# A change to a kernel

A Trainium2 kernel in Tile. Each change is traced through the code before it is run; then its result is given, and at the end why.

## The inputs

From the reference program:

~~~python
D_MODEL = 1024
BATCH = 1
SEQ = 256
DEPTH = 1
D_CONV = D_MODEL // 2
D_POOL = D_MODEL // 2
D_SC = D_MODEL // 2
CONV_A_K = 31
SC_K = 3
POOL_WINDOWS = (2, 4, 8, 16)
N_POOL_GROUPS = len(POOL_WINDOWS)
POOL_GROUP_DIM = D_POOL // N_POOL_GROUPS
POOL_OUT_DIM = D_MODEL // N_POOL_GROUPS
MAX_WINDOW = max(POOL_WINDOWS)
N_BRANCH = 3
PROJ_SPLITS = (D_CONV, 2 * D_CONV, 2 * D_CONV + D_POOL, 2 * D_CONV + D_POOL + D_SC,
               2 * D_CONV + D_POOL + 2 * D_SC, 2 * D_CONV + D_POOL + 3 * D_SC)
D_IN_PROJ = 2 * D_CONV + D_POOL + 3 * D_SC + N_BRANCH * D_MODEL
N_MEM = 256
XATTN_HEADS = 4
XATTN_HEAD_DIM = D_MODEL // XATTN_HEADS
MOE_GROUPS = 4
EXPERTS_PER_GROUP = 4
N_EXPERTS = MOE_GROUPS * EXPERTS_PER_GROUP
EXPERT_TOP_K = 2
D_EXPERT = D_MODEL // 4
EPS = 1e-6
DEPTH_2 = 2
N_MIXERS = 2
N_NSA_LAYERS = (DEPTH_2 + 1) // 2
N_DIFF_LAYERS = DEPTH_2 // 2
HEAD_DIM = 64
ROPE_DIM = HEAD_DIM // 4
ROPE_THETA = 500000.0
NSA_HEADS = D_MODEL // HEAD_DIM
def setup_inputs(seed=0):
    out = dict(first_inputs(seed))
    for name, value in second_inputs(seed + 1).items():
        if name != "x":
            out[name + "_2"] = value
    return out
def setup_inputs(seed=0):
    import zlib
    import numpy as np
    out = dict(_drawn_inputs(seed))
    spreads = {}
    factors = {'ln_a_g': 2.955,
     'ln_a_b': 2.871,
     'pool_scale': 4.573,
     'norm_x_g': 8.0,
     'norm_mem_g': 4.842,
     'b_rg': 8.0,
     'b_re': 8.0,
     'norm_f_g': 3.289,
     'ln_mix_g_2': 8.0,
     'ln_mlp_g_2': 2.886,
     'b_ada_2': 2.696,
     'nsa_b_gate_2': 8.0,
     'nsa_q_gain_2': 8.0,
     'nsa_k_gain_2': 8.0,
     'nsa_pe_k_2': 8.0,
     'nsa_pe_v_2': 3.385,
     'diff_q_gain_2': 8.0,
     'diff_k_gain_2': 8.0,
     'diff_lk1_2': 3.752,
     'diff_lq2_2': 8.0,
     'diff_lk2_2': 8.0,
     'diff_subln_g_2': 172.739}
    for name, (base, spread) in spreads.items():
        noise = np.random.default_rng([zlib.crc32(name.encode()), seed]).standard_normal(out[name].shape)
        drawn = base * np.exp(spread * noise) if base else spread * noise
        out[name] = __import__('jax').numpy.asarray(drawn.astype(out[name].dtype))
    for name, factor in factors.items():
        out[name] = (out[name] * factor).astype(out[name].dtype)
    return out
~~~

## The kernel

This version passes the check below. Parts that the changes do not touch are left out, as marked.

~~~python
import math
from contextlib import ExitStack
import numpy as np
import concourse.bass as bass
import concourse.tile as tile
from concourse import mybir
from concourse._compat import with_exitstack
from concourse.masks import make_identity
F32 = mybir.dt.float32
F32R = mybir.dt.float32r
BF = mybir.dt.bfloat16
I32 = mybir.dt.int32
AF = mybir.ActivationFunctionType
OP = mybir.AluOpType
AX = mybir.AxisListType
P = 128
S = 256
D = 1024
# ... lines 19 to 33 stand in the diff
    nc = tc.nc
    V, SC, G, T = nc.vector, nc.scalar, nc.gpsimd, nc.tensor
    cp = ctx.enter_context(tc.tile_pool(name="consts", bufs=1))
    wr = ctx.enter_context(tc.tile_pool(name="wraw", bufs=6))
    wh = ctx.enter_context(tc.tile_pool(name="whl", bufs=6))
    act = ctx.enter_context(tc.tile_pool(name="act", bufs=2))
    sm = ctx.enter_context(tc.tile_pool(name="small", bufs=4))
    dp = ctx.enter_context(tc.tile_pool(name="dram", bufs=1, space=bass.MemoryType.DRAM))
    pa = ctx.enter_context(tc.tile_pool(name="psum_ada", bufs=1, space=bass.MemoryType.PSUM, reuse_waits="tile"))
    psum = {}
    KIND = {"fm": "mm", "tm": "mm", "s0": "mm", "s1": "mm", "gu": "mm", "logits": "mm", "cmp": "mm",
            "ada": "ada", "ss": "ss", "o": "acc", "mo": "acc", "py": "acc"}
    def phase(**n):
        end_phase()
        psum["st"] = ExitStack()
        psum["pool"] = psum["st"].enter_context(tc.tile_pool(name="psum", bufs=1, space=bass.MemoryType.PSUM, reuse_waits="tile"))
# ... lines 50 to 54 left out
    def bank(name="ax"):
        tag = KIND.get(name, "ax")
        if tag == "ada":
            return pa.tile([P, 512], F32, name=name)
        if tag not in psum["n"]:
            tag = "acc" if tag == "ss" else "mm"
        return psum["pool"].tile([P, 512], F32, tag=tag, name=name, bufs=psum["n"][tag])
    def bcast_row(ap1d, n):
        return bass.AP(tensor=ap1d.tensor, offset=ap1d.offset, ap=[[0, P], [1, n]])
    fence = {}
    last = {}
    def behind(e, ins):
        if e in fence:
            tc.add_manual_dep(ins.ins, fence[e].ins.name, NOSYNC, reason="behind the norm")
        return ins
    def wfetch(parts, raw=None):
        raw = wr.tile([P, CH], F32, tag="raw", name="raw") if raw is None else raw
        for view, src in parts:
            last["w"] = nc.sync.dma_start(view(raw), src)
        return raw
    def wsplit(raw, n):
        hi = wh.tile([P, CH], F32R, tag="whi", name="whi")
        lo = wh.tile([P, CH], F32R, tag="wlo", name="wlo")
        behind("A", SC.activation(hi[:, :n], raw[:, :n], AF.Copy))
        last["lo"] = behind("V", V.tensor_tensor(lo[:, :n], raw[:, :n], hi[:, :n].bitcast(F32), op=OP.subtract))
        return hi, lo
    def wload(parts, n):
        return wsplit(wfetch(parts), n)
    class wmat:
# ... lines 84 to 96 left out
        def load(self, n=None):
            w2d, K, c0, cols = self.src
            while len(self.res) < K and n != 0:
                if not self.raws:
                    self.fetch(1)
                hl = wsplit(self.raws.pop(0), self.nk * cols)
# ... lines 103 to 108 left out
    def mm_fm(ps, w, x, xk, c, first, last, ncol=P, **kw):
# ... lines 110 to 113 left out
    def mm_tm(ps, xT, xk, t0, w, first, last):
        xh, xl = xT
        T.matmul(ps, xh[:, xk, t0:t0 + P], w[0], start=first, stop=False)
        T.matmul(ps, xh[:, xk, t0:t0 + P], w[1], start=False, stop=False)
        return T.matmul(ps, xl[:, xk, t0:t0 + P], w[0], start=False, stop=last)
    def fm_block(w2d, K, c0, x, w=None, first=False):
        w = w.load() if w else wmat(w2d, K, c0, 256)
        ps = bank("fm")
# ... lines 122 to 132 left out
    def tm_steps(w2d, c0, xT, emit, cols=512, w=None):
        w = w.load() if w else wmat(w2d, KD, c0, cols)
        for t in range(2):
            ps = bank("tm")
            for k in range(KD):
                fence["T"] = mm_tm(ps[:, :cols], xT, k, t * P, w[k], k == 0, k == KD - 1)
            tick()
            later(emit(t, ps))
            yield
    def tm_block(*a, **kw):
# ... lines 143 to 149 stand in the diff
        if next(gen, pending) is not pending:
            pending.append(gen)
# ... lines 152 to 159 left out
        live, gens, r = [], list(gens), 0
# ... lines 161 to 169 left out
                "V": V.tensor_tensor(lo, src, hi.bitcast(F32), op=OP.subtract)}
# ... lines 171 to 179 left out
    def newton(ss, y, h, t, scale, add=EPS, p=P):
        ln(t, ss, bias=epsc[:p, {EPS: 0, EPS * EPS: 1}[add]], scale=scale)
        V.tensor_scalar(h, ss, -0.5 * scale, -0.5 * add, op0=OP.mult, op1=OP.add)
        SC.activation(y, t, AF.Exp, scale=-0.5)
        V.tensor_tensor(t, y, y, op=OP.mult)
        V.tensor_tensor(t, t, h, op=OP.mult)
        V.scalar_tensor_tensor(y, t, 1.5, y, op0=OP.add, op1=OP.mult)
# ... lines 187 to 205 left out
    def rstd(ss, add=EPS):
# ... lines 207 to 209 left out
    class norm:
        def __init__(self, gA, gB=None, at=0):
            self.gA, self.gB = gA, gB
            self.ss = bank("ss")
            self.hT = act_pair("hT", at)
        def squares(self, c):
            xs = xT[:, 2 * c:2 * c + 2, :]
            sq = act.tile([P, 2, S], F32, tag="qs", name="qs", bufs=1) if c == 0 else nt("sq")
            if c < 3:
                SC.activation(sq, xs, AF.Square)
            else:
                for f in range(2):
                    SC.activation(sq[:, f, :], xs[:, f, :], AF.Square)
            yield
            if c == 0:
                self.qs = sq
            elif c < 3:
                V.tensor_tensor(self.qs, self.qs, sq, op=OP.add)
            if c >= 2:
                for f in range(2):
                    fence["T"] = T.matmul(self.ss[:, :S], ones, (sq if c == 3 else self.qs)[:, f, :],
                                          start=c == 2 and f == 0, stop=c == 3 and f == 1)
        def finish(self, add=EPS):
            for e in "AV":
                fence.pop(e, None)
            r = rstd(self.ss[:, :S], add)
            hi, lo = self.hT
            for k0, n in ((0, 1), (1, 1), (2, 2), (4, 2), (6, 2)):
                ks = slice(k0, k0 + n)
                h = nt("h")[:, :n, :]
                V.tensor_tensor(h, xT[:, ks, :], bc(r.unsqueeze(1), [n, S]), op=OP.mult)
                for f in range(n):
                    k = k0 + f
                    if self.gB is not None and k % 4 == 3:
                        V.tensor_scalar(h[:, f, :], h[:, f, :], self.gA[:, k:k + 1], self.gB[:, k:k + 1],
                                        op0=OP.mult, op1=OP.add)
                    elif self.gB is None:
                        SC.activation(h[:, f, :], h[:, f, :], AF.Copy, scale=self.gA[:, k:k + 1])
                    else:
                        SC.activation(h[:, f, :], h[:, f, :], AF.Identity, scale=self.gA[:, k:k + 1],
                                      bias=self.gB[:, k:k + 1])
                fence.update(hilo(hi[:, ks, :], lo[:, ks, :], h))
            return self.hT
    def resid(c, ps, gate=None, nx=None):
# ... lines 254 to 263 left out
    def to_fm(h, aT, t, g):
        hi, lo = aT
# ... lines 266 to 275 left out
    def out_first(aT, w, k1, k0=0, ps=None):
        ps = ps or bank("fm")
# ... lines 278 to 282 left out
    def out_proj(aT, w2d, nx, gate=None, ws=(), ps0=None, res=None):
# ... lines 284 to 300 left out
    def bc(a, shape):
        return a.to_broadcast([P] + shape)
# ... lines 303 to 305 left out
    G.iota(jp, pattern=[[1, P]], base=0, channel_multiplier=-1, allow_small_or_imprecise_dtypes=True)
# ... lines 307 to 310 left out
    cond = cp.tile([P, KD], F32, name="cond")
# ... lines 312 to 317 left out
        ps = bank()
# ... lines 319 to 325 left out
    ada_todo = [(i, s, kk) for i, s in ((0, SH1), (0, SC1), (0, G1), (0, SH2), (0, SC2), (0, G2), (1, SH1), (1, SC1),
                                        (1, SH2), (1, G1), (1, SC2), (1, G2)) for kk in range(KD)]
    ada_bank = pa.tile([P, 2, S], F32, name="ada")
    ada_ready = []
    ada_part = {}
    ada_done = []
    def ada_load(n, pool):
        for _ in range(n):
            if not ada_todo:
                return
            i, s, kk = ada_todo.pop(0)
            raw = pool.tile([P, D], F32, tag="ada", name="ada")
            behind("D", nc.sync.dma_start(raw, A["w_ada_2"][i, kk * P:(kk + 1) * P, s * D:(s + 1) * D]))
            ada_ready.append((i, s, kk, raw))
# ... lines 340 to 343 left out
    def ada_mm(n=1, pool=None):
        for _ in range(n):
            if not ada_ready:
                return
            i, s, kk, raw = ada_ready.pop(0)
            if kk == 0:
                ada_part.update(ps=ada_bank[:, len(ada_done) % 2, :], new=True, acc=None)
            if pool is not None:
                new = ada_part["acc"] is None
                if new:
                    ada_part["acc"] = pool.tile([P, D], F32, tag="adv", name="adv", bufs=1)
# ... lines 355 to 363 stand in the diff
                ada_part["new"] = False
            if kk == KD - 1:
                if ada_part["acc"] is not None:
                    ada_rows(ones[:, :32], ada_part["acc"], ada_part["new"], True)
                later(ada_end(i, s, ada_part["ps"]))
                ada_done.append((i, s))
# ... lines 370 to 382 left out
    def ada_step(n, pool, v=False):
        for _ in range(n):
            if not ada_ready:
                ada_load(1, pool)
            ada_mm(1, pool if v else None)
    def adaln(i, j, g):
        assert {(i, 3 * j + SH1), (i, 3 * j + SC1)} <= set(ada_read)
        m = modc[:, i, 24 * j:24 * j + 24]
        gA = cp.tile([P, KD], F32, name="gA")
        V.scalar_tensor_tensor(gA, m[:, 8:16], 1.0, g, op0=OP.add, op1=OP.mult)
        return gA, m[:, 0:8]
# ... lines 394 to 396 left out
    with tc.tile_pool(name="kv", bufs=1, reuse_waits="tile") as kvp:
# ... lines 398 to 411 left out
        with tc.tile_pool(name="mix", bufs=1, reuse_waits="tile") as mx:
# ... lines 413 to 434 left out
            for c in range(4):
                ps = turned(hs, "hT", c)
                for f in range(2):
                    k = 2 * c + f
                    fence["A"] = SC.activation(hT[0][:, k, :], ps[:, f, :], AF.Copy, scale=c0_[:, k:k + 1])
                    fence["V"] = V.scalar_tensor_tensor(hT[1][:, k, :], ps[:, f, :], c0_[:, k:k + 1],
                                                        hT[0][:, k, :].bitcast(F32), op0=OP.mult, op1=OP.subtract)
            for c in range(4):
                V.tensor_copy(xT[:, 2 * c:2 * c + 2, :], turned(xr, "fm", c))
            w1 = wmat(win, KD, 512, 256)
# ... lines 445 to 451 stand in the diff
                norm_rows(m, m)
                to_fm(m, aM, t, g_mem)
# ... lines 454 to 464 left out
            kk = cp.tile([P, 2, 8], F32, name="kk")
# ... lines 466 to 482 left out
            rows = mx.tile([37, 512], F32, tag="sg", name="rows", bufs=4)
# ... lines 484 to 518 left out
                sg = mx.tile([P, 2, S], F32, tag="sg", name="sg", bufs=4)
# ... lines 520 to 531 left out
                sg = mx.tile([P, 2, S], F32, tag="sg", name="cx", bufs=4)
# ... lines 533 to 535 left out
                cv = mx.tile([P, 2, S], F32, tag="sg", name="cv", bufs=4)
# ... lines 537 to 564 left out
            aT = []
            def conv_norm():
                onesc = mx.tile([P, P], F32, tag="sg", name="onesc", bufs=4)
# ... lines 568 to 579 left out
                lt = mx.tile([P, 2, S], F32, tag="sg", name="lt", bufs=4)
# ... lines 581 to 589 left out
                aT.extend(mx.tile([P, 4, S], F32R, tag="acT" + c, name="aL" + c) for c in "hl")
                hilo(*aT, acv)
            mf = mx.tile([P, KD, S], F32, name="mf")
            for o in range(4):
                g1 = proj(16 + o)
                s1 = mx.tile([P, 2, S], F32, tag="sg", name="s1", bufs=4)
# ... lines 596 to 606 left out
                s2 = mx.tile([P, 2, S], F32, tag="sg", name="s2", bufs=4)
                SC.activation(s2, g2, AF.Sigmoid)
                ps = fm_block(A["w_c_out"][0], 4, 256 * o, cT)
                V.tensor_tensor(s2, ps, s2, op=OP.mult)
                V.tensor_tensor(mo, mo, s2, op=OP.add)
# ... lines 612 to 618 stand in the diff
                SC.activation(s0, proj(12 + o), AF.Sigmoid)
                s0s.append(s0)
            drain()
            for o in range(4):
                if o >= 2:
                    s0 = mx.tile([P, 2, S], F32, tag="sg", name="s0", bufs=4)
                    SC.activation(s0, proj(12 + o), AF.Sigmoid)
                    s0s.append(s0)
                s0 = s0s[o]
                ps = fm_block(A["w_a_out"][0], 4, 256 * o, aT)
                mo = mf[:, 2 * o:2 * o + 2, :]
                V.tensor_tensor(s0, ps, s0, op=OP.mult)
                V.tensor_tensor(mo, mo, s0, op=OP.add)
                hilo(mT[0][:, 2 * o:2 * o + 2, :], mT[1][:, 2 * o:2 * o + 2, :], mo)
# ... lines 633 to 639 stand in the diff
            wq = wmat(A["w_xq"][0], KD, 0, 256)
            drain()
# ... lines 642 to 648 stand in the diff
                qT = xp.tile([P, 2, S], F32, name="qT")
                SC.activation(qT, ps, AF.Copy)
# ... lines 651 to 656 left out
                mxs = sm.tile([P, 2], F32, tag="xm", name="xm")
# ... lines 658 to 660 left out
                E = xp.tile([P, 2, S], F32, name="E")
# ... lines 662 to 682 left out
                hilo(oT[0][:, 2 * h:2 * h + 2, :], oT[1][:, 2 * h:2 * h + 2, :],
                     ps.rearrange("p (f q) -> p f q", f=2))
            grow = xp.tile([P, D], F32, name="grow", bufs=1)
# ... lines 686 to 693 stand in the diff
            with nc.allow_non_contiguous_dma(reason="router weights"):
                nc.sync.dma_start(wrt[:, :, 0:4], A["w_rg"][0].rearrange("(k p) c -> p k c", p=P))
                nc.sync.dma_start(wrt[:, :, 4:20], A["w_re"][0].rearrange("(k p) c -> p k c", p=P))
            V.tensor_tensor(wrt, wrt, bc(g_ffn.unsqueeze(2), [KD, 32]), op=OP.mult)
# ... lines 698 to 700 left out
            xM = act.tile([P, 2, D], F32, tag="aTh", name="xM")
            lgb, ssb = bank("logits"), bank("ss")
            rq = {}
            def resid_r(c, ps, gate, nx):
# ... lines 705 to 725 left out
                elif c < 3:
                    V.tensor_tensor(rq["qs"], rq["qs"], sq, op=OP.add)
                if c >= 2:
                    for f in range(2):
                        fence["T"] = T.matmul(ssb[32:64, :S], ones[:, :32], (sq if c == 3 else rq["qs"])[:, f, :],
                                              start=c == 2 and f == 0, stop=c == 3 and f == 1)
                V.tensor_tensor(xM[:, :, 256 * c:256 * c + 256], pz.rearrange("p (t d) -> p t d", t=2),
# ... lines 733 to 738 stand in the diff
            SC.activation(lf[0:32, :], lgb[:32, :S], AF.Copy)
            V.tensor_copy(lf[32:64, :], ssb[32:64, :S])
            pl = bank()
            for t in range(2):
                fence["T"] = T.transpose(pl[:, 64 * t:64 * t + 64], lf[:, t * P:(t + 1) * P], ident[:64, :64])
            pl = pl[:, :128].rearrange("p (t c) -> p t c", t=2)
            rM = inv_rms(pl[:, :, 32], 2, 1.0 / D, "rM", cp)
# ... lines 746 to 752 stand in the diff
        nc.sync.dma_start(r, bcast_row(ap1d, n))
# ... lines 754 to 758 left out
        V.reduce_sum(ss, sq, axis=AX.X)
        return inv_rms(ss, n, 1.0 / dim, tag)
    def head_norm(pool, dst, src, n, gain, tag):
        V.tensor_tensor(dst, src, gain, op=OP.mult)
        r = head_rstd(pool, src, n, 64, tag)
        V.tensor_tensor(dst, dst, bc(r.unsqueeze(2), [n, 64]), op=OP.mult)
    def rope(pool, dst, src, t, n):
        cb = bc(cos[:, t, :].unsqueeze(1), [n, 8])
        sb = bc(sin[:, t, :].unsqueeze(1), [n, 8])
        x1, x2 = src[:, :, 0:8], src[:, :, 8:16]
        u = [pool.tile([P, n, 8], F32, tag=f"ro{n}{j}", name="ro") for j in range(4)]
        V.tensor_tensor(u[0], x1, cb, op=OP.mult)
        V.tensor_tensor(u[1], x2, sb, op=OP.mult)
        V.tensor_tensor(u[2], x2, cb, op=OP.mult)
# ... lines 773 to 786 stand in the diff
        slot_i = mp.tile([P, 512], F32, name="slot_i")
        G.iota(slot_i, pattern=[[1, 512]], base=0, channel_multiplier=0, allow_small_or_imprecise_dtypes=True)
        def st(shape, name):
            return mp.tile([P] + shape, F32, name=name)
        lg = L[:, :, 0:4]
        def first_max(l, nm):
            m = st([2], nm + "m")
            V.reduce_max(m, l, axis=AX.X)
            oh = st([2, 4], nm + "o")
            V.tensor_tensor(oh, l, bc(m.unsqueeze(2), [2, 4]), op=OP.is_equal)
# ... lines 797 to 803 stand in the diff
        T.matmul(pr[:, 0:4], tri, goh[:, 0, :], start=True, stop=True)
        T.matmul(pr[:, 4:8], ones, goh[:, 0, :], start=True, stop=False)
# ... lines 806 to 818 stand in the diff
        V.reduce_sum(rnk, rk, axis=AX.X)
        V.tensor_tensor(rk, goh, bc(b128.unsqueeze(1), [2, 4]), op=OP.mult)
        slot = st([2], "slot")
        V.reduce_sum(slot, rk, axis=AX.X)
        V.tensor_tensor(slot, slot, rnk, op=OP.add)
        okm = st([2], "okm")
        V.tensor_scalar(okm, rnk, 128.0, None, op0=OP.is_lt)
        cmax = st([1], "cmax")
        V.reduce_max(cmax, pr[:, 8:12], axis=AX.X)
        over = mp.tile([P, 1], I32, name="over")
        V.tensor_scalar(over, cmax, 128.0, None, op0=OP.is_gt)
        ada_load(N_R, ad)
        def gating():
            dg = st([2, 4], "dg")
            V.tensor_tensor(dg, lg, bc(gm_.unsqueeze(2), [2, 4]), op=OP.subtract)
            SC.activation(dg, dg, AF.Exp)
            gs = st([2], "gs")
            V.reduce_sum(gs, dg, axis=AX.X)
            gv = st([2], "gv")
            V.reciprocal(gv, gs)
            le = st([2, 4, 4], "le")
            for t in range(2):
                V.tensor_tensor(le[:, t], L[:, t, 4:20].rearrange("p (g j) -> p g j", g=4),
                                bc(goh[:, t, :].unsqueeze(2), [4, 4]), op=OP.mult)
            ls = st([2, 4], "ls")
            for t in range(2):
                V.reduce_sum(ls[:, t, :], le[:, t].rearrange("p g j -> p j g"), axis=AX.X)
            m1, o1 = first_max(ls, "e1")
            V.scalar_tensor_tensor(ls, o1, -3.0e38, ls, op0=OP.mult, op1=OP.add)
            m2, o2 = first_max(ls, "e2")
            V.tensor_tensor(m2, m2, m1, op=OP.subtract)
            SC.activation(m2, m2, AF.Exp)
            dn = st([2], "dn")
            V.tensor_scalar(dn, m2, 1.0, None, op0=OP.add)
            V.reciprocal(dn, dn)
            V.tensor_tensor(dn, dn, gv, op=OP.mult)
# ... lines 855 to 889 stand in the diff
            for gi in range(4):
                for t in range(2):
                    T.matmul(ps[:, gi * 4:gi * 4 + 4], Pf[:, t, gi * P:(gi + 1) * P], o1[:, t, :],
                             start=t == 0, stop=t == 1)
            gsl = mp.tile([P, 16], F32, tag="gsl", name="gsl")
            V.tensor_copy(gsl, ps[:, :16])
            PT = mp.tile([P, 4, S], F32R, tag="PT", name="PT")
            for q in range(2):
                ps = bank()
                for j in range(2):
                    for t in range(2):
# ... lines 901 to 921 stand in the diff
                    log_exp()
                V.scalar_tensor_tensor(sg, ps[:, 0:256], gsl[:, E:E + 1], sg, op0=OP.mult, op1=OP.mult)
                V.tensor_tensor(sg, ps[:, 256:512], sg, op=OP.mult)
                yield
# ... lines 926 to 947 stand in the diff
                y = (mp.tile([P, D], F32R, tag="yh", name="yh"), mp.tile([P, D], F32R, tag="yl", name="yl"))
                for n in range(2):
# ... lines 950 to 955 stand in the diff
                        d = 2 * c + f
                        for hl in range(2):
                            T.matmul(po[:, f * S:(f + 1) * S], y[hl][:, d * P:(d + 1) * P], PT[:, gi, :],
                                     start=hl == 0, stop=hl == 1)
                    xs = xT[:, 2 * c:2 * c + 2, :]
                    V.tensor_tensor(xs, po.rearrange("p (f q) -> p f q", f=2), xs, op=OP.add)
                    if nx is not None and gi == 3:
                        if c == 0:
                            sqs.append(mp.tile([P, 4, 2, S], F32, tag="sq", name="sq"))
                            sqs.append(split)
                        sq = sqs[0][:, c]
                        SC.activation(sq, xs, AF.Square)
                        for f in range(2):
                            k = 2 * c + f
                            fence["T"] = T.matmul(nx.ss[:, :S], gfe[:, k:k + 1].to_broadcast([P, P]), sq[:, f, :], start=k == 0,
# ... lines 971 to 977 stand in the diff
                tc.add_manual_dep(ld.ins, Pm_ins.ins.name, NOSYNC, reason="behind the places")
        with tc.If(flag > 0, preferred_fallthrough_block=False):
            sl2 = st([2], "sl2")
# ... lines 981 to 987 stand in the diff
        V.tensor_scalar(gfe, gfe, EPS, None, op0=OP.add)
        gA, gB = adaln(0, 0, g_mix0)
        gfA = cp.tile([P, KD], F32, name="gfA")
# ... lines 991 to 997 stand in the diff
        fence["D"] = last["w"]
        ada_load(N_N, ad)
        hT = nx.finish(EPS * EPS)
        ss = bank("ss1")
        for k in range(KD):
            behind("T", T.matmul(ss[:, :S], ones, sqs[0][:, k // 2, k % 2, :], start=k == 0, stop=k == KD - 1))
        ada_mm(N_N)
# ... lines 1005 to 1014 left out
    def cmp_weights(w1, half):
        raw = ad.tile([P, CH], F32, tag="ada", name="rawc")
        r3 = raw.rearrange("p (k c) -> p k c", k=8)
        nc.sync.dma_start(r3, A[w1][0, half * 1024:half * 1024 + 1024, :].rearrange("(k p) c -> p k c", p=P))
        return r3
    w = A["nsa_w_in_2"][0]
    with ExitStack() as st2:
        ad = st2.enter_context(tc.tile_pool(name="ad4", bufs=B_N, reuse_waits="tile"))
        npl = st2.enter_context(tc.tile_pool(name="nsa", bufs=1, reuse_waits="tile"))
        nw = st2.enter_context(tc.tile_pool(name="nsw", bufs=2, reuse_waits="tile"))
        cl = st2.enter_context(tc.tile_pool(name="cmp", bufs=1, reuse_waits="tile"))
        if True:
# ... lines 1027 to 1031 left out
            behind("V", V.tensor_scalar(nbg, nbg, -1.0, None, op0=OP.mult))
# ... lines 1033 to 1092 left out
            if True:
                Z = act.tile([P, 2, 1056], F32, tag="aTh", name="Z")
                Zg = Z[:, :, 0:1024].rearrange("p k (g q) -> p k g q", g=4)
                def emit_c(t, ps):
# ... lines 1097 to 1104 left out
                    for kv in range(2):
# ... lines 1106 to 1112 left out
                        else:
                            SC.activation(Zg[64:128, kv, :, 127:255], z3[64:128], AF.Copy)
                def compress():
                    hid = cl.tile([P, 2, 4, 16], F32, name="hid")
                    behind("V", V.memset(hid, 0.0))
# ... lines 1118 to 1120 left out
                    nc.sync.dma_start(w2[:, 0, :], A["nsa_w_ck2_2"][0])
                    nc.sync.dma_start(w2[:, 1, :], A["nsa_w_cv2_2"][0])
# ... lines 1123 to 1129 stand in the diff
                                                     start=kt == 0, stop=kt == 15))
                        V.tensor_copy(pecol[:, kv:kv + 1], pc[:, 64:65])
# ... lines 1132 to 1144 left out
                    kc = cl.tile([64, 64], F32, name="kc")
# ... lines 1146 to 1171 left out
                    behind("V", V.memset(Vc, 0.0))
# ... lines 1173 to 1176 left out
                for kv, pe in enumerate(("nsa_pe_k_2", "nsa_pe_v_2")):
                    per = cl.tile([16, P], F32, tag="per", name="per", bufs=2)
                    nc.sync.dma_start(per, A[pe][0].rearrange("(k l) d -> k (l d)", l=2))
# ... lines 1180 to 1186 stand in the diff
                later(gate_block())
            PcT = npl.tile([P, 4, S], F32, name="PcT")
            def cmp_probs(t):
                al = nw.tile([P, 16], F32, tag="al", name="al")
                G.iota(al, pattern=[[16, 16]], base=31 - t * P, channel_multiplier=-1,
                       allow_small_or_imprecise_dtypes=True)
                mb = nw.tile([P, 16], F32, tag="mb", name="mb")
                behind("V", V.tensor_scalar(mb, al, 0.0, NEG, op0=OP.is_gt, op1=OP.mult))
                behind("V", V.tensor_scalar(al, al, 0.0, None, op0=OP.is_le))
# ... lines 1196 to 1225 left out
            wo += [wmat(A["nsa_w_out_2"][0], KD, 256 * c, 256, 0, 2) for c in (1, 2)]
# ... lines 1227 to 1233 stand in the diff
                b0 = 64 * (p_ % 2)
                n = (t + 1) * 256
                ss = [bank("s0"), bank("s1")]
                for hp in range(2):
                    q = qrT[:, 2 * p_ + hp, t * P:(t + 1) * P]
                    for k in (kTd, kTl):
                        T.matmul(ss[hp][:, :n], q, k[:, gi, 0:t + 1].rearrange("p a s q -> p (a s q)"), start=k is kTd,
# ... lines 1241 to 1248 left out
                if t == 0:
                    E0 = nw.tile([P, 2, 2, 1, P], F32, tag="s2", bufs=NS2, name="E0")
                    E = [E0[:, 0], E0[:, 1]]
                else:
                    E = [nw.tile([P, 2, 2, P], F32, tag="s2", bufs=NS2, name="E") for _ in range(2)]
# ... lines 1254 to 1286 left out
                for s in range(2):
                    for a in range(t + 1):
                        for hp in range(2):
                            T.matmul(o_[64 * hp:64 * hp + 64, :], vTM[:, a, s, gi, :], PT[hp, s, a],
                                     start=s == 0 and a == 0, stop=False, skip_group_check=True)
                T.matmul(o_, Vc[b0:b0 + 64, gi, :], PcT[b0:b0 + 64, gi, t * P:(t + 1) * P], start=False, stop=True,
                         skip_group_check=True)
                if t == 1:
# ... lines 1295 to 1303 stand in the diff
    def mlp(i, nx, ad):
        ada_load((N_M0, N_M1)[i], ad)
        ada_mm(1)
        w0 = wmat(A["w_mlp_in_2"][i], KD, 0, 256)
        drain()
        hT = nx.finish()
        ada_mm((N_M0, N_M1)[i] - 1)
        w1, w2_ = A["w_mlp_in_2"][i], A["w_mlp_out_2"][i]
        with tc.tile_pool(name="mlp", bufs=3, reuse_waits="tile") as mq:
# ... lines 1313 to 1336 left out
            for j in range(1, 16):
# ... lines 1338 to 1340 left out
                if i == 0:
                    for _ in range(2):
                        if left:
                            ada_load(1, ad)
                            left -= 1
                        if len(ada_ready) > (ADA_A if left else 0):
                            ada_mm(1, ad)
            nx = None
# ... lines 1349 to 1355 stand in the diff
        return nx
    def store(c):
        yield
        ps = bank()
# ... lines 1360 to 1365 left out
    with tc.tile_pool(name="ad2", bufs=B_M, reuse_waits="tile") as ad:
        nx = mlp(0, nx, ad)
# ... lines 1368 to 1372 left out
    with tc.tile_pool(name="ad5", bufs=4, reuse_waits="tile") as ad, tc.tile_pool(name="dif", bufs=1, reuse_waits="tile") as npl, tc.tile_pool(name="dfw", bufs=2, reuse_waits="tile") as nw:
        lv = npl.tile([P, 4, 64], F32, name="lv")
        for j, nm in enumerate(("lq1", "lk1", "lq2", "lk2")):
# ... lines 1376 to 1411 left out
        def values():
            for n in range(2):
                def emit_v(t, ps):
                    SC.activation(vM[:, t, 512 * n:512 * n + 512], ps, AF.Copy)
                    yield
                yield from tm_steps(w, 2048 + 512 * n, hT, emit_v)
                wo.extend(wmat(A["diff_w_out_2"][0], KD, 256 * c, 256, None if c == 0 else 0, 2 * min(c, 1))
# ... lines 1419 to 1425 stand in the diff
            r = head_rstd(nw, o3, 4, 128, "sr")
            on = nw.tile([P, 4, P], F32, tag="s2", bufs=NS2, name="on")
            V.tensor_tensor(on, o3, bc(r.unsqueeze(2), [4, P]), op=OP.mult)
# ... lines 1429 to 1435 left out
            hi, lo = (v[:, 2 * h2:2 * h2 + 2, :] for v in oT)
            fence["A"] = SC.activation(hi, z, AF.Copy, scale=slg)
            fence["V"] = V.scalar_tensor_tensor(lo, z, slg, hi.bitcast(F32), op0=OP.mult, op1=OP.subtract)
        def head(h):
# ... lines 1440 to 1454 left out
            E = [nw.tile([P, 2, (t + 1) * P], F32, tag="s2", bufs=NS2, name="E") for t in range(2)]
# ... lines 1456 to 1471 left out
            aT = nw.tile([P, 3, P], F32, tag="s2", bufs=NS2, name="aT")
# ... lines 1473 to 1481 left out
        def fill(r):
            if next(vs, vs) is vs:
                tick()
                if len(ada_todo) > N_M1:
                    ada_step(1, ad)
        skewed([head(h) for h in range(8)], fill)
        while len(ada_todo) > N_M1:
# ... lines 1489 to 1495 stand in the diff
    end_phase()
_INS = ['x', 'mem', 'norm_mix_g', 'w_in', 'conv_a_w', 'conv_a_b', 'ln_a_g', 'ln_a_b', 'w_a_out', 'w_pool_grp',
        'pool_scale', 'conv_c_w', 'w_c_out', 'w_o', 'norm_x_g', 'norm_mem_g', 'w_xq', 'w_xkv', 'w_xo', 'norm_ffn_g',
        'w_rg', 'b_rg', 'w_re', 'b_re', 'w_e_gate', 'w_e_up', 'w_e_down', 'norm_f_g', 'c_2', 'positions_2',
        'ln_mix_g_2', 'ln_mlp_g_2', 'w_ada_2', 'b_ada_2', 'w_mlp_in_2', 'w_mlp_out_2', 'nsa_w_in_2', 'nsa_b_gate_2',
        'nsa_q_gain_2', 'nsa_k_gain_2', 'nsa_pe_k_2', 'nsa_w_ck1_2', 'nsa_w_ck2_2', 'nsa_pe_v_2', 'nsa_w_cv1_2',
# ... lines 1502 to 1517 left out
~~~

## The check

Each version is built for the chip and then run in the instruction-level simulator with its race detector on. The run must end, and the outputs must be finite and agree with the reference within bounds. A version can fail by a data race, a semaphore race, a deadlock, NaN or inf, wrong values, a read of memory that it has not written, or a refusal by the build. The simulator fills memory that was never written with NaN and refuses most reads of bytes that still belong to an earlier tile. Tile gives a tile its slot at its first write; tiles of one tag take their slots in the order in which the code first writes them, while other ready work may be reordered; a deadlock over slots is found when the kernel is built.

## Change 1, to the kernel above

~~~diff
--- before.py
+++ after.py
@@ -19,15 +19,16 @@
 KD = 8
 CH = 1024
 NS2 = 8
-B_N = 2
+B_N = 4
 B_X, N_W, N_X = 10, 8, 8
 B_M, N_M0, N_V, N_D, N_M1 = 8, 8, 24, 8, 8
 ADA_A = 5
 N_R = 4
-N_P = 3
+N_P = 2
 N_N = 3
 EPS = 1e-6
 NEG = -1e30
+EA = 8
 NOSYNC = mybir.DependencyInfo(mybir.DependencyClass.NoSync, mybir.DependencyReason.DATA)
 @with_exitstack
 def two_blocks_kernel(ctx, tc, A, out):
@@ -143,7 +144,7 @@
         for _ in tm_steps(*a, **kw):
             pass
     def act_pair(name="aT", at=0):
-        return tuple(act.tile([P, KD * S + 32], F32R, tag="aT" + c, name=name + c)[:, at:at + KD * S]
+        return tuple(act.tile([P, KD * S + 256], F32R, tag="aT" + c, name=name + c)[:, at:at + KD * S]
                      .rearrange("p (k q) -> p k q", k=KD) for c in "hl")
     pending = []
     def later(gen):
@@ -355,9 +356,9 @@
                 for c in range(2):
                     acc, r = (v[:, 512 * c:512 * c + 512] for v in (ada_part["acc"], raw))
                     if new:
-                        V.tensor_scalar(acc, r, cond[:, kk:kk + 1], None, op0=OP.mult)
+                        behind("V", V.tensor_scalar(acc, r, cond[:, kk:kk + 1], None, op0=OP.mult))
                     else:
-                        V.scalar_tensor_tensor(acc, r, cond[:, kk:kk + 1], acc, op0=OP.mult, op1=OP.add)
+                        behind("V", V.scalar_tensor_tensor(acc, r, cond[:, kk:kk + 1], acc, op0=OP.mult, op1=OP.add))
             else:
                 ada_rows(cond[:, kk:kk + 1].to_broadcast([P, 32]), raw, ada_part["new"],
                          kk == KD - 1 and ada_part["acc"] is None)
@@ -445,7 +446,7 @@
             gc = cols(72, "gcols", vec("norm_mem_g"), vec("norm_x_g"), vec("norm_ffn_g"),
                       A["norm_f_g"].rearrange("(k p) -> k p", p=P), vec("pool_scale"), vec("ln_mix_g_2"), vec("ln_mlp_g_2"))
             g_mem, g_x, g_ffn, g_f, pscol, g_mix0, g_mix1, g_mlp0, g_mlp1 = (gc[:, 8 * j:8 * j + 8] for j in range(9))
-            aM = act_pair("memT", 4)
+            aM = act_pair("memT")
             for t in range(2):
                 m = rowt("memx")
                 nc.sync.dma_start(m, A["mem"][0, t * P:(t + 1) * P, :])
@@ -612,7 +613,7 @@
                 if o == 2:
                     drain()
                     later(conv_norm())
-            mT = act_pair("mT", 12)
+            mT = act_pair("mT", 8)
             s0s = []
             for o in range(2):
                 s0 = mx.tile([P, 2, S], F32, tag="sg", name="s0", bufs=4)
@@ -633,7 +634,7 @@
         phase(mm=3, ax=3, ss=1)
         with tc.tile_pool(name="xa", bufs=2, reuse_waits="tile") as xp, tc.tile_pool(name="ad", bufs=B_X, reuse_waits="tile") as ad:
             log_exp()
-            nx = norm(g_x, at=2)
+            nx = norm(g_x, at=8)
             out_proj(mT, A["w_o"][0], nx)
             ada_load(N_W, ad)
             ada_mm(1)
@@ -642,7 +643,7 @@
             hT = nx.finish()
             ada_mm(N_W - 1)
             ada_load(N_X, ad)
-            oT = act_pair("oT", 24)
+            oT = act_pair("oT", 16)
             scale = 256 ** -0.5
             def head(h):
                 ps = fm_block(A["w_xq"][0], KD, 256 * h, hT, None if h else wq, h == 0)
@@ -686,8 +687,8 @@
             nc.sync.dma_start(grow, bcast_row(A["norm_ffn_g"][0], D))
             skewed([head(h) for h in range(4)])
             def gate_up(E, kc):
-                return [(lambda r, u=u: r.rearrange("p (k u f) -> p k u f", k=2, u=2)[:, :, u, :],
-                         A[nm][0, E, kc * 256:kc * 256 + 256, :].rearrange("(k p) f -> p k f", p=P))
+                return [(lambda r, u=u: r.rearrange("p (u k f) -> p u k f", k=2, u=2)[:, u],
+                         A[nm][0, E, kc * 256:kc * 256 + 256, :].rearrange("(p k) f -> p k f", k=2))
                         for u, nm in enumerate(("w_e_gate", "w_e_up"))]
             wrt = xp.tile([P, KD, 32], F32, name="wrt", bufs=1)
             G.memset(wrt, 0.0)
@@ -733,6 +734,8 @@
                                 bc(grow[:, 256 * c:256 * c + 256].unsqueeze(1), [2, S]), op=OP.mult)
             out_proj(oT, A["w_xo"][0], None, res=resid_r)
             pre = [wfetch(gate_up(i // 4, i % 4)) for i in range(6)]
+            split0 = [wsplit(r, CH) for r in pre[:4]]
+            pre += [wfetch(gate_up(i // 4, i % 4)) for i in range(6, 10)]
             drain()
             ada_mm(1)
             lf = xp.tile([64, S], F32, name="lf", bufs=1)
@@ -746,7 +749,7 @@
             L = cp.tile([P, 2, 20], F32, name="L")
             for t in range(2):
                 V.scalar_tensor_tensor(L[:, t, :], pl[:, t, 0:20], rM[:, t:t + 1], brt, op0=OP.mult, op1=OP.add)
-            ada_mm(N_X - 1)
+            ada_mm(3)
     bp = ctx.enter_context(tc.tile_pool(name="b2", bufs=1))
     def row64(ap1d, name, n=64):
         r = bp.tile([P, n], F32, name=name)
@@ -773,14 +776,14 @@
         V.tensor_tensor(u[3], x1, sb, op=OP.mult)
         V.tensor_tensor(dst[:, :, 0:8], u[0], u[1], op=OP.subtract)
         V.tensor_tensor(dst[:, :, 8:16], u[2], u[3], op=OP.add)
-    with (tc.tile_pool(name="ad3", bufs=5, reuse_waits="tile") as ad,
+    with (tc.tile_pool(name="ad3", bufs=4, reuse_waits="tile") as ad,
           tc.tile_pool(name="moe", bufs=1, reuse_waits="tile") as mp):
         phase(mm=2, ax=2, acc=2, ss=1)
         w4 = mp.tile([P, 4], F32, name="w4")
         b128 = mp.tile([P, 4], F32, name="b128")
         for j in range(4):
-            V.memset(w4[:, j:j + 1], float(4 - j))
-            V.memset(b128[:, j:j + 1], float(128 * j))
+            G.memset(w4[:, j:j + 1], float(4 - j))
+            G.memset(b128[:, j:j + 1], float(128 * j))
         tri = mp.tile([P, P], F32, name="tri")
         G.affine_select(out=tri, in_=ones, pattern=[[1, P]], compare_op=OP.is_gt, fill=0.0, base=0,
                         channel_multiplier=-1)
@@ -797,7 +800,7 @@
             V.tensor_tensor(oh, oh, bc(w4.unsqueeze(1), [2, 4]), op=OP.mult)
             r = st([2], nm + "r")
             V.reduce_max(r, oh, axis=AX.X)
-            V.tensor_tensor(oh, oh, bc(r.unsqueeze(2), [2, 4]), op=OP.is_equal)
+            fence["H"] = V.tensor_tensor(oh, oh, bc(r.unsqueeze(2), [2, 4]), op=OP.is_equal)
             return m, oh
         gm_, goh = first_max(lg, "g")
         pr = bank("rank")
@@ -806,13 +809,19 @@
         T.matmul(pr[:, 4:8], tri, goh[:, 1, :], start=False, stop=True)
         T.matmul(pr[:, 8:12], ones, goh[:, 0, :], start=True, stop=False)
         T.matmul(pr[:, 8:12], ones, goh[:, 1, :], start=False, stop=True)
+        ada_mm(N_X - 4)
         hM = (mp.tile([P, 2, D], F32R, name="hMh"), mp.tile([P, 2, D], F32R, name="hMl"))
-        for t in range(2):
-            for c in range(2):
-                hi, lo = (v[:, t, 512 * c:512 * c + 512] for v in hM)
+        for c in range(2):
+            for t in range(2):
+                hi = hM[0][:, t, 512 * c:512 * c + 512]
                 xm = xM[:, t, 512 * c:512 * c + 512]
                 SC.activation(hi, xm, AF.Copy, scale=rM[:, t:t + 1])
-                V.scalar_tensor_tensor(lo, xm, rM[:, t:t + 1], hi.bitcast(F32), op0=OP.mult, op1=OP.subtract)
+        def rows_lo(t, c):
+            hi, lo = (v[:, t, 512 * c:512 * c + 512] for v in hM)
+            return V.scalar_tensor_tensor(lo, xM[:, t, 512 * c:512 * c + 512], rM[:, t:t + 1], hi.bitcast(F32),
+                                          op0=OP.mult, op1=OP.subtract)
+        for t in range(2):
+            behind("H", rows_lo(t, 0))
         rk = st([2, 4], "rk")
         V.tensor_tensor(rk, pr[:, 0:8].rearrange("p (t g) -> p t g", t=2), goh, op=OP.mult)
         rnk = st([2], "rnk")
@@ -855,35 +864,33 @@
             V.tensor_tensor(m2, m2, dn, op=OP.mult)
             V.tensor_tensor(o1, o1, bc(dn.unsqueeze(2), [2, 4]), op=OP.mult)
             V.tensor_tensor(o2, o2, bc(m2.unsqueeze(2), [2, 4]), op=OP.mult)
-            V.tensor_tensor(o1, o1, o2, op=OP.add)
-            return o1
+            return o1, V.tensor_tensor(o1, o1, o2, op=OP.add)
         sqb = mp.tile([P, 2, CH], F32, tag="sq", name="pre")
-        for i in range(6, 6 + N_P):
-            pre.append(wfetch(gate_up(i // 4, i % 4), sqb[:, i - 6, :] if i < 8 else ad.tile([P, CH], F32, tag="ada", name="pre")))
+        for i in range(10, 10 + N_P):
+            pre.append(wfetch(gate_up(i // 4, i % 4), sqb[:, i - 10, :]))
         def places(slot, okm, name):
             Pm = mp.tile([P, 2, 512], F32R, name=name)
             for t in range(2):
                 ins = V.tensor_scalar(Pm[:, t, :], slot_i, slot[:, t:t + 1], okm[:, t:t + 1],
                                       op0=OP.is_equal, op1=OP.mult)
             return Pm, ins
-        def moe_pass(Pm, nx=None, pre=(), wraw=None):
+        def moe_pass(Pm, nx=None, wtile=None):
             Pf = Pm.bitcast(F32)
             xg = []
-            def gather(gp):
-                pr = act_pair("xg", (8, 16)[gp])
-                xg.append(pr)
-                for d in range(8):
-                    ps = bank()
-                    for hl in range(2):
-                        for t in range(2):
-                            fence["T"] = T.matmul(ps[:, hl * S:(hl + 1) * S], hM[hl][:, t, d * P:(d + 1) * P],
-                                                  Pm[:, t, gp * S:(gp + 1) * S], start=t == 0, stop=t == 1)
-                    ah = SC.activation(pr[0][:, d, :], ps[:, 0:S], AF.Copy)
-                    vl = V.tensor_copy(pr[1][:, d, :], ps[:, S:2 * S])
-                    if gp == 0 and d in (0, 3):
-                        fence["A"], fence["V"] = ah, vl
-            gather(0)
-            o1 = gating()
+            def gather(gp, d):
+                if d == 0:
+                    xg.append(act_pair("xg"))
+                cs = slice(256 * (d // 2) + d % 2, 256 * (d // 2) + 256, 2)
+                ps = bank()
+                for hl in range(2):
+                    for t in range(2):
+                        fence["T"] = T.matmul(ps[:, hl * S:(hl + 1) * S], hM[hl][:, t, cs],
+                                              Pm[:, t, gp * S:(gp + 1) * S], start=t == 0, stop=t == 1)
+                SC.activation(xg[gp][0][:, d, :], ps[:, 0:S], AF.Copy)
+                V.tensor_copy(xg[gp][1][:, d, :], ps[:, S:2 * S])
+            for d in range(8):
+                gather(0, d)
+            o1, gated = gating()
             if nx is not None:
                 ada_mm(N_R)
             ps = bank()
@@ -901,21 +908,28 @@
                         T.transpose(ps[:, j * S + t * P:j * S + (t + 1) * P],
                                     Pf[:, t, (2 * q + j) * P:(2 * q + j + 1) * P], ident)
                 V.tensor_copy(PT[:, 2 * q:2 * q + 2, :], ps.rearrange("p (j q) -> p j q", j=2))
-            gather(1)
             py = {}
             def expert(E):
                 gi, e = divmod(E, 4)
                 xe = xg[gi // 2]
                 s0 = (gi % 2) * P
-                wgu = []
+                if E == 1:
+                    fence["V"] = gated
+                ps = bank("gu")
                 for kc in range(4):
                     i = 4 * E + kc
-                    hl = wsplit(pre[i] if i < len(pre) else wfetch(gate_up(E, kc), wraw and wraw()), CH)
-                    for k in range(2):
-                        wgu.append(tuple(w[:, k * 512:(k + 1) * 512] for w in hl))
-                ps = bank("gu")
-                for k in range(8):
-                    mm_tm(ps, xe, k, s0, wgu[k], k == 0, k == 7)
+                    if wtile:
+                        hl = wtile(gate_up(E, kc))
+                    elif i < len(split0):
+                        hl = split0[i]
+                    else:
+                        hl = wsplit(pre[i] if i < len(pre) else wfetch(gate_up(E, kc)), CH)
+                    for j in range(2):
+                        k = 2 * kc + j
+                        mm_tm(ps.rearrange("p (u f) -> p u f", u=2), xe, k, s0,
+                              [w.rearrange("p (u k f) -> p u k f", k=2, u=2)[:, :, j, :] for w in hl], k == 0, k == 7)
+                if E < 8:
+                    gather(1, E)
                 sg = mp.tile([P, 256], F32, tag="sg", name="sg", bufs=2)
                 SC.activation(sg, ps[:, 0:256], AF.Sigmoid)
                 if E == 15 and nx is not None:
@@ -926,22 +940,20 @@
                 pt = bank()
                 for f in range(2):
                     T.transpose(pt[:, f * P:(f + 1) * P], sg[:, f * P:(f + 1) * P], ident)
-                aT = (mp.tile([P, 2, P], F32R, tag="eah", name="eah", bufs=2),
-                      mp.tile([P, 2, P], F32R, tag="eal", name="eal", bufs=2))
+                aT = tuple(mp.tile([P, 2 * P + 32], F32R, tag="ea" + c, name="ea" + c, bufs=2)[:, EA:EA + 2 * P]
+                           .rearrange("p (f q) -> p f q", f=2) for c in "hl")
                 split = hilo(aT[0], aT[1], pt[:, :256].rearrange("p (f q) -> p f q", f=2))
                 if E == 15 and nx is not None:
                     fence.update(split)
                 yield
-                if wraw:
-                    wd = [wsplit(wfetch([(lambda r: r, A["w_e_down"][0, E, k * P:(k + 1) * P, :])], wraw()), 1024)
-                          for k in range(2)]
-                else:
+                if not wtile:
                     wd = wmat(A["w_e_down"][0, E], 2, 0, 1024)
                 if e == 0:
                     py[gi] = [bank("py") for _ in range(2)]
                 for k in range(2):
+                    hl = wtile([(lambda r: r, A["w_e_down"][0, E, k * P:(k + 1) * P, :])]) if wtile else wd[k]
                     for n in range(2):
-                        mm_tm(py[gi][n], aT, k, 0, tuple(w[:, 512 * n:512 * n + 512] for w in wd[k]),
+                        mm_tm(py[gi][n], aT, k, 0, tuple(w[:, 512 * n:512 * n + 512] for w in hl),
                               e == 0 and k == 0, e == 3 and k == 1)
                 if e < 3:
                     return
@@ -950,6 +962,9 @@
                     cs = slice(512 * n, 512 * n + 512)
                     split = hilo(y[0][:, cs], y[1][:, cs], py[gi][n])
                 yield
+                if E == 11:
+                    yield
+                    yield
                 for c in range(4):
                     po = bank("po")
                     for f in range(2):
@@ -971,7 +986,9 @@
                                      stop=k == KD - 1)
             skewed([expert(E) for E in range(16)])
         drain()
-        Pm, Pm_ins = places(slot, okm, "Pm")
+        Pm, fence["H"] = places(slot, okm, "Pm")
+        for t in range(2):
+            Pm_ins = behind("H", rows_lo(t, 1))
         loads, (flag,) = nc.values_load_multi_w_load_instructions(over[0:1, 0:1], min_val=0, max_val=1)
         for ld in loads:
             if ld.ins.engine == Pm_ins.ins.engine:
@@ -981,7 +998,13 @@
             ok2 = st([2], "ok2")
             V.tensor_scalar(sl2, slot, -128.0, None, op0=OP.add)
             V.tensor_scalar(ok2, rnk, 128.0, None, op0=OP.is_ge)
-            moe_pass(places(sl2, ok2, "Pm2")[0], wraw=lambda: mp.tile([P, CH], F32, tag="rawx", name="rawx"))
+            def wtile(parts):
+                raw = wfetch(parts, mp.tile([P, CH], F32, tag="rawx", name="rawx"))
+                hi, lo = (mp.tile([P, CH], F32R, tag="whx" + c, name="whx" + c) for c in "hl")
+                SC.activation(hi, raw, AF.Copy)
+                V.tensor_tensor(lo, raw, hi.bitcast(F32), op=OP.subtract)
+                return hi, lo
+            moe_pass(places(sl2, ok2, "Pm2")[0], wtile=wtile)
         fence.clear()
         gfe = cp.tile([P, KD], F32, name="gfe")
         V.tensor_tensor(gfe, g_f, g_f, op=OP.mult)
@@ -991,7 +1014,7 @@
         V.tensor_tensor(gfA, g_f, gA, op=OP.mult)
         sqs = []
         nx = norm(gfA, gB)
-        moe_pass(Pm, nx, pre)
+        moe_pass(Pm, nx)
         wc = wmat(A["nsa_w_in_2"][0], KD, 1024, 512, 2)
         fence.update(sqs[1])
         wc.load(1)
@@ -1123,7 +1146,7 @@
                     for kv, w1 in enumerate(("nsa_w_ck1_2", "nsa_w_cv1_2")):
                         pc = bank("cmp")
                         for half in range(2):
-                            r3 = cmp_weights(w1, half)
+                            r3 = cw.pop(0)
                             for k in range(8):
                                 kt = 8 * half + k
                                 behind("T", T.matmul(pc[:, :65], r3[:, k, :], Z[:, kv, 2 * kt:2 * kt + 1025:16],
@@ -1180,7 +1203,9 @@
                     ps = bank()
                     T.transpose(ps[:, :16], per, ident[:16, :16])
                     V.tensor_copy(Z[:, kv, 1024:1056:2], ps[:, :16])
+                cw = [cmp_weights("nsa_w_ck1_2", half) for half in range(2)]
                 q_block(0)
+                cw += [cmp_weights("nsa_w_cv1_2", half) for half in range(2)]
                 q_block(1)
                 later(compress())
                 later(rescale())
@@ -1227,7 +1252,7 @@
             tick()
             tick()
             ada_step(0, ad)
-            oT = act_pair("oT", 28)
+            oT = act_pair("oT", 16)
             po = {}
             def att(p_, t):
                 gi = p_ // 2
@@ -1295,9 +1320,12 @@
                     fence.update(hilo(oT[0][:, p_, :], oT[1][:, p_, :], po[p_][:, :S]))
             def fill(r):
                 tick()
-                if len(ada_todo) > 56:
-                    ada_step(1, ad)
+                if ada_ready:
+                    ada_mm(1)
+                ada_load(min(B_N - len(ada_ready), len(ada_todo) - 56), ad)
+            ada_load(B_N, ad)
             skewed([att(p_, t) for p_ in range(8) for t in range(2)], fill)
+            ada_mm(len(ada_ready))
             drain()
     nx = norm(*adaln(0, 1, g_mlp0), at=16)
     out_proj(oT, A["nsa_w_out_2"][0], nx, gate(0, 0), wo)
@@ -1349,7 +1377,7 @@
             if i == 0:
                 assert not ada_ready
                 ada_load(N_D, ad)
-                nx = norm(*adaln(1, 0, g_mix1), at=4)
+                nx = norm(*adaln(1, 0, g_mix1))
             down((14, us[14]), (15, us[15]))
             if i == 1:
                 drain()
@@ -1419,7 +1447,7 @@
                           for c in ((0,), (1, 2))[n])
         wo = []
         vs = values()
-        oT = act_pair("oT", 20)
+        oT = act_pair("oT", 16)
         po = {}
         def finish(h2):
             o3 = po[h2].rearrange("p (b d) -> p b d", b=4)
@@ -1489,7 +1517,7 @@
             ada_step(1, ad)
         ps = out_first(oT, wo[0], 6)
         drain()
-    nx = norm(*adaln(1, 1, g_mlp1), at=8)
+    nx = norm(*adaln(1, 1, g_mlp1), at=16)
     out_proj(oT, A["diff_w_out_2"][0], nx, gate(1, 0), wo, ps)
     with tc.tile_pool(name="ad6", bufs=B_M, reuse_waits="tile") as ad:
         mlp(1, nx, ad)
~~~

### Trace

1. The diff, in order.
   - Constants: B_N 2→4, N_P 3→2, new EA=8.
   - `act_pair` tiles widen to KD*S+256 = 2304 elements, with new `at` values (4, 12, 2, 24, 28, 20, 8 become 0, 8, 8, 16, 16, 16, 16, and the 8 and 16 of the xg pairs become 0).
   - The accumulating V operations in `ada_mm` go through `behind("V", …)`.
   - `gate_up` gets layout `(u k f)` from source rows `(p k)`.
   - `split0` splits four raws early. `pre` fetches 6..9 now go into the `raw` tag.
   - `ada_mm(N_X - 1)` becomes `ada_mm(3)` plus a later `ada_mm(N_X - 4)`.
   - Pool ad3 goes 5→4. `w4`/`b128` memsets move to G.
   - `fence["H"]` appears, and the hi and lo halves of `hM` are written separately.
   - `gather` becomes per-d with strided columns, and gather(1) is spread over E<8.
   - `wtile` with tags whxh/whxl serves the overflow pass. The `ea` tiles widen, and E==11 yields twice more.
   - `cw` prefetches the compression weights. `fill` in the attention keeps B_N loads ahead.

2. Does the expert contraction still pair the same rows? `gate_up` puts source row 256*kc + 2p + k at partition p, as `"(p k) f -> p k f"` with k=2. The raw holds 2·2·256 = 1024 = CH elements, and view `[:, u]` is [P,2,256], as is the source. `cs = slice(256*(d//2) + d%2, 256*(d//2) + 256, 2)` gives 128 columns 256*(d//2) + d%2 + 2p.
   - d=0: columns 0,2,..,254; matmul k=0 is kc=0, j=0, rows 0,2,..,254.
   - d=3: columns 257,..,511; k=3 is kc=1, j=1, rows 257,..,511.
   - d=7: columns 769,..,1023; kc=3, j=1, the same.
   
   The moving operand is `[:, :, j, :]`, [P,2,256], into ps viewed as [P,2,256], so gate lies in 0:256 and up in 256:512, as the Sigmoid and products read. One output is 512 fp32, exactly one bank, which is the limit the Trainium skill states for PSUM. The step of 2 is in the free dimension, so partitions still come from dim 0. The pairing holds.

3. Are all `hM` bytes written before `gather`? hi: four ACT writes over c,t cover both rows and all 1024 columns. lo: `rows_lo(t, 0)` covers columns 0..511 for both t, and `rows_lo(t, 1)` after `places` covers 512..1023 for both, before the If. `fence["H"]` exists at its first use because `first_max(lg, "g")` sets it; at the second use it is the last Pm write. Both fences are V instructions preceding V instructions, so the NoSync edges run forwards. `xM` is read last at `rows_lo(1, 1)`, before the first xg write.

4. Slots of aTh (bufs 2). In first-write order: oT, xM, xg0, xg1 of the If pass, then xg0 and xg1 of the main pass. xg0 follows oT's readers and xg1 follows xM's, which are all earlier. xg1 fills d=E at E=0..7 and is first read at E=8 (`xg[gi // 2]`, gi=2), so all eight d exist. `nx.hT` is called early but first written in `finish`, so it takes no slot meanwhile.

5. Can `split0` and the weight queues deadlock? The raw tag has six slots: pre 0..5, then 6..9 take those freed by the four splits, leaving 4..9 live. pre 10 and 11 sit in `sqb`, [P,2,1024]. whl has six slots per tag, with four held by split0.
   - E=0 consumes split0[0..3], interleaving matmuls.
   - E=1 splits pre 4..7: two slots are free, the third and fourth follow E=0's kc=0 and kc=1 matmuls.
   - E=2 uses pre 8..11; E=3 fetches afresh.
   
   The wd fetch of E=0 comes after two yields. If `skewed` starts one generator per round, E=1's splits precede it and free raws; that body is left out. The If pass lies between split0 and its use, but it uses whx and rawx rather than whl, so it asks for no held slot. There each `wtile` is consumed by matmuls before the next call. The later `sq` tile reuses sqb's slot at gi=3, long after E=2.

6. `fence["V"] = gated` at E==1: gated precedes it in code and depends only on gating data, so later splits behind it form no cycle. After the If pass `fence.clear()` drops its fences. The extra yields of E==11 put its po loop two rounds later; y is rewritten only at E=15, a later generator, and the xT additions are tracked writes.

7. ada counts: N_X=8 loads come from pool "ad", consumed 1 + 3 + 4. The matmuls of the last four `ada_mm` steps read raws after `with … name="ad"` has closed, while ad3 and moe may sit on the same bytes. Is that a read of foreign bytes? Tile's release of a tile depends on all its accessors, and the new pools carry `reuse_waits="tile"`, so a tile landing there would wait for these matmuls. They need their loaded raws, cond and the ada bank, none of which depends on ad3 or moe tiles, so that wait is no cycle. Whether the builder refuses an access after a pool's end is not shown; this place stays the weakest. The 8 groups finish before `drain()`, so `adaln(0, 0)` finds its rows read. ad3 with four slots serves N_R=4, then N_N=3, since the `pre` tile there is gone.

8. `cw`: four ada-tag tiles, B_N=4. Pop order ck1 half 0,1 then cv1 half 0,1 matches the kv, half loops; the list is filled before `later(compress())`. In attention, four loads go first. Each trip multiplies one and loads `min(4 - len, todo - 56)`, and a non-positive count loads nothing. The remainder is multiplied and drained before the pool ends, so no raw leaks there.

9. `ea` tiles: 288 elements, slice 8..264, rearranged to [P,2,128]; written and read by the same view. Largest act view is at=16: 16+2048 ≤ 2304. G.memset writes SBUF fp32 columns, which GpSimd may do; the Trainium skill forbids it PSUM only.

10. Space: the moe phase gains whx 8192, ea 512, and act 2·(9216−8448) + 2·(9216−8320) = 3328, and loses 4096: +7936 bytes. The nsa phase gains 8192 + 3328 bytes. Totals cannot be formed, as the consts and several pools are left out.

11. Weighing: layout, slots, fences and counts close. The riskiest new access is the read of four raws after pool "ad" ends, closed by the release depending on all accessors and by `reuse_waits="tile"`; next is the untotalled space. A refusal by the build would be met first if either went wrong, but the printed lines show neither. The version is expected to pass.

Verdict before the run: it passes the check (chance of passing: 66 in 100).

### Result

The version passed the check.

## Why change 1 passed

A near version deadlocked:

~~~text
DeadlockException: Deadlock detected!
Tile xgh_4288 (needed by I-4295, InstActivation from kernel.py::888) is waiting for a slot of tag 'aTh' of pool 'act' (bufs=2); all of that tag's slots are held by xM_3606, xgh_4113.
Tile ax_4365 (needed by I-4366, InstMatmult from kernel.py::941) is waiting for a slot of tag 'ax' (without tag= or offset=, a tile's tag is its name) of pool 'psum' (bufs=2); all of that tag's slots are held by ax_4290, ax_4354.
Tile sg_4432 (needed by I-4433, InstActivation from kernel.py::933) is waiting for a slot of tag 'sg' (without tag= or offset=, a tile's tag is its name) of pool 'moe' (bufs=2); all of that tag's slots are held by sg_4297, sg_4361.
[cut]
~~~

From that version to this one:

~~~diff
--- before.py
+++ after.py
@@ -783,6 +783,6 @@
         b128 = mp.tile([P, 4], F32, name="b128")
         for j in range(4):
-            V.memset(w4[:, j:j + 1], float(4 - j))
-            V.memset(b128[:, j:j + 1], float(128 * j))
+            G.memset(w4[:, j:j + 1], float(4 - j))
+            G.memset(b128[:, j:j + 1], float(128 * j))
         tri = mp.tile([P, P], F32, name="tri")
         G.affine_select(out=tri, in_=ones, pattern=[[1, P]], compare_op=OP.is_gt, fill=0.0, base=0,
@@ -821,5 +821,6 @@
             return V.scalar_tensor_tensor(lo, xM[:, t, 512 * c:512 * c + 512], rM[:, t:t + 1], hi.bitcast(F32),
                                           op0=OP.mult, op1=OP.subtract)
-        behind("H", rows_lo(0, 0))
+        for t in range(2):
+            behind("H", rows_lo(t, 0))
         rk = st([2, 4], "rk")
         V.tensor_tensor(rk, pr[:, 0:8].rearrange("p (t g) -> p t g", t=2), goh, op=OP.mult)
@@ -987,5 +988,6 @@
         drain()
         Pm, fence["H"] = places(slot, okm, "Pm")
-        Pm_ins = behind("H", rows_lo(1, 0))
+        for t in range(2):
+            Pm_ins = behind("H", rows_lo(t, 1))
         loads, (flag,) = nc.values_load_multi_w_load_instructions(over[0:1, 0:1], min_val=0, max_val=1)
         for ld in loads:
@@ -1003,10 +1005,6 @@
                 V.tensor_tensor(lo, raw, hi.bitcast(F32), op=OP.subtract)
                 return hi, lo
-            for t in range(2):
-                rows_lo(t, 1)
             moe_pass(places(sl2, ok2, "Pm2")[0], wtile=wtile)
         fence.clear()
-        for t in range(2):
-            rows_lo(t, 1)
         gfe = cp.tile([P, KD], F32, name="gfe")
         V.tensor_tensor(gfe, g_f, g_f, op=OP.mult)
~~~

Tag `aTh` has two slots, and `gather(1, E)` needs the second at E=0. First writes run oT, `xM`, xg0, xg1, so the overflow pass's xg0 takes oT's slot and xg1 must take `xM`'s. A tile's release depends on all its accessors. Here every reader of `xM` precedes `with tc.If(flag > 0`: the hi writes, `rows_lo(t, 0)` and, after `places`, `Pm_ins = behind("H", rows_lo(t, 1))`. That last loop keeps it right.

The near version called `rows_lo(t, 1)` inside the If, ahead of `moe_pass`, and again after `fence.clear()`. The second call reads `xM` beyond the If. An If is scheduled as a discrete unit, so that read cannot move into it, while xg1 inside it waits for the slot that the read keeps busy. The rule comes from Tile's release and If behaviour; the message confirms the slot. It names `xgh_4288` waiting on `aTh`, held by `xM_3606` and `xgh_4113`. That these two xgh tiles are xg1 and xg0 of the overflow pass is likely, since the message names no pass. The `ax` and `sg` waits are likely downstream: experts whose gather(1) cannot proceed keep their banks and `sg`. The deadlock was found while building, so nothing reached a chip.

The trace in hindsight. The forecast was right. Steps 3 and 4 decided it: `xM` "is read last at `rows_lo(1, 1)`", before the If, and "xg1 follows xM's". Neither says why the If's boundary matters, and step 11 ranked the pool "ad" read and the space above this slot.

Step 7 is false in "The 8 groups finish": eight loads are eight `kk` chunks, as many as one (i, s) group holds, since KD is 8. The count 1 + 3 + 4 is correct.

Step 5 rested on the left-out `skewed` body, step 7 on unseen builder behaviour. The pass settles, for the build and simulator, the read after the pool's end, the space and the weight slots.

To carry over. When a read of a tile written before an If is moved relative to that If, and the If's body takes a new tile of the same tag, list that tag's slots and check, where the new tile needs the old one's slot, that the old tile's last reader in code order stands before the If.
